# A change to a kernel

A Trainium2 kernel in raw Bass. Each change is traced through the code before it is run; then its result is given, and at the end why.

## The inputs

From the reference program:

~~~python
D_MODEL = 2048
BATCH = 1
SEQ = 256
DEPTH = 1
CHUNK = 64
N_MEM = 256
MIX_WIDTH = D_MODEL
W_A = MIX_WIDTH // 2
G_A = 8
GA_DIM = W_A // G_A
SGU_BLOCK = 128
W_B = MIX_WIDTH - W_A
H_B = 8
DH_B = W_B // H_B
Q_BLOCK = 128
X_HEADS = 4
X_DH = D_MODEL // X_HEADS
D_FF = 5632
EPS = 1e-6
kernel_name = "hybrid_sgu_stickbreak_macaron_block"
_drawn_inputs = setup_inputs
def setup_inputs(seed: int = 0) -> dict:
    key = jax.random.key(seed)
    ks = jax.random.split(key, 32)
    f32 = jnp.float32
    def w(k, shape, fan_in):
        return jax.random.normal(k, shape, f32) * (fan_in ** -0.5)
    def gain(k, shape):
        return 1.0 + 0.05 * jax.random.normal(k, shape, f32)
    L = DEPTH
    return {
        "x": jax.random.normal(ks[0], (BATCH, SEQ, D_MODEL), f32),
        "mem": jax.random.normal(ks[1], (BATCH, N_MEM, D_MODEL), f32),
        "ffn1_norm": gain(ks[2], (L, D_MODEL)),
        "ffn1_w_in": w(ks[3], (L, D_MODEL, 2 * D_FF), D_MODEL),
        "ffn1_w_out": w(ks[4], (L, D_FF, D_MODEL), D_FF),
        "mix_norm": gain(ks[5], (L, D_MODEL)),
        "w_mix_in": w(ks[6], (L, D_MODEL, 2 * W_A + 3 * W_B), D_MODEL),
        "ln_v_gain": gain(ks[7], (L, W_A)),
        "ln_v_bias": 0.02 * jax.random.normal(ks[8], (L, W_A), f32),
        "spatial_w": w(ks[9], (L, G_A, SGU_BLOCK, SGU_BLOCK), SGU_BLOCK),
        "spatial_b": 1.0 + 0.1 * jax.random.normal(ks[10], (L, G_A, SGU_BLOCK), f32),
        "gnorm_a": gain(ks[11], (L, W_A)),
        "gnorm_b": gain(ks[12], (L, W_B)),
        "w_mix_out": w(ks[13], (L, MIX_WIDTH, D_MODEL), MIX_WIDTH),
        "cross_norm": gain(ks[14], (L, D_MODEL)),
        "mem_norm": gain(ks[15], (L, D_MODEL)),
        "w_cq": w(ks[16], (L, D_MODEL, D_MODEL), D_MODEL),
        "w_ckv": w(ks[17], (L, D_MODEL, 2 * D_MODEL), D_MODEL),
        "w_co": w(ks[18], (L, D_MODEL, D_MODEL), D_MODEL),
        "ffn2_norm": gain(ks[19], (L, D_MODEL)),
        "ffn2_w_in": w(ks[20], (L, D_MODEL, 2 * D_FF), D_MODEL),
        "ffn2_w_out": w(ks[21], (L, D_FF, D_MODEL), D_FF),
        "final_norm": gain(ks[22], (D_MODEL,)),
    }
def setup_inputs(seed=0):
    import zlib
    import numpy as np
    out = dict(_drawn_inputs(seed))
    spreads = {}
    factors = {'ln_v_gain': 3.582,
     'ln_v_bias': 8.0,
     'cross_norm': 8.0,
     'mem_norm': 8.0,
     'ffn2_norm': 4.025}
    for name, (base, spread) in spreads.items():
        noise = np.random.default_rng([zlib.crc32(name.encode()), seed]).standard_normal(out[name].shape)
        drawn = base * np.exp(spread * noise) if base else spread * noise
        out[name] = __import__('jax').numpy.asarray(drawn.astype(out[name].dtype))
    for name, factor in factors.items():
        out[name] = (out[name] * factor).astype(out[name].dtype)
    return out
~~~

## The kernel

This version passes the check below. Parts that the changes do not touch are left out, as marked.

~~~python
from contextlib import ExitStack
import concourse.bass as bass
from concourse import mybir
from concourse.alu_op_type import AluOpType as ALU
P = 128
D = 2048
TOK = 256
FF = 5632
W_GROUP = 1024
HEADS_B = 8
EPS = 1e-6
CH = 512
NT = TOK // P
UK = 2
RING = 4
DC = D // CH
KT = D // P
U8 = KT // UK
FKT = FF // P
U22 = FKT // UK
# ... lines 21 to 33 left out
CKV_COLS = [D + CH * c for c in range(DC)] + [CH * c for c in range(DC)]
# ... lines 35 to 45 left out
SQUARES = [("x", DC), ("h1", DC), ("mem", DC), ("ya", 2), ("yb", 2), ("h2", DC), ("h3", DC),
# ... lines 47 to 56 left out
def number(order, name, k=0):
    n = 0
    for other, count in order:
        if other == name:
            return n + k
        n += count
    raise KeyError(name)
def split_number(name, k=0):
    return number([f for f in FILLS if f[0] not in PLAIN_FILLS], name, k)
Y_FILLS = ["ya0", "ya1", "yb0", "yb1"]
Y_AT = [(0, 4), (1, 4), (6, 4), (7, 4)]
H3_AT = [(2, 7), (3, 1), (4, 1)]
Y_GAINS = [GAIN_AT["gnorm_a"], GAIN_AT["gnorm_a"] + 4, GAIN_AT["gnorm_b"], GAIN_AT["gnorm_b"] + 4]
CO_PAIR = ([(0, u) for u in range(U8 - 2)] + [(1, u) for u in range(U8 - 2)]
           + [(0, U8 - 2), (0, U8 - 1), (1, U8 - 2), (1, U8 - 1)])
def ring_distance(u, after_long):
    if u >= RING or not after_long:
        return RING
    return U22 % RING if u < U22 % RING else U22 % RING + RING
def slot_loads(base, slot):
    n, at = 0, 0
    while at < base:
        length = U22 if FFN1_OUT <= at < MIX_IN or at >= FFN2_OUT else U8
        n += len(range(slot, length, RING))
        at += length
    return n
def encoder_block(nc, x, x_cols, mem, mem_cols, gain_cols, ws_cols, ffn1_w_in, ffn1_w_out, w_mix_in,
                  ln_v_gain, ln_v_bias, w_mix_out, w_cq, w_ckv, w_co, ffn2_w_in, ffn2_w_out,
                  final_norm, out):
    f32 = mybir.dt.float32
    f32r = mybir.dt.float32r
    ACT = mybir.ActivationFunctionType
    AX = mybir.AxisListType.X
    ctx = ExitStack()
    with ctx:
        def sb(name, shape, dt=f32, scope=ctx):
            return scope.enter_context(nc.sbuf_tensor(name, shape, dt))
        def sem(name):
# ... lines 95 to 112 stand in the diff
        later = sb("later", [P, P])
        gains = sb("gains", [P, N_GAINS])
        minus_half = sb("minus_half", [P, 8])
        sq = sb("sq", [P, stat("out0"), NT, DC])
        out_sq = sb("out_sq", [P, NT, DC + 1])
        tot = sb("tot", [P, len(STATS), 8])
        rstd = sb("rstd", [P, len(STATS), 8])
        bn = sb("bn", [P, 8, 6])
# ... lines 121 to 126 stand in the diff
            mem_t = sb("mem_t", [P, KT, TOK], f32, region)
        with ExitStack() as region:
            hid_hi = sb("hid_hi", [P, FKT - KT, TOK], f32r, region)
            hid_lo = sb("hid_lo", [P, FKT - KT, TOK], f32r, region)
        with ExitStack() as region:
            qk_t = sb("qk_t", [P, 2 * HEADS_B, TOK], f32, region)
            uv = sb("uv", [P, NT, 2 * W_GROUP], f32, region)
            with ExitStack() as inner:
                vb = sb("vb", [P, NT, W_GROUP], f32, inner)
                z = sb("z", [P, 2, 384], f32, inner)
                sp = sb("sp", [P, 2, 384], f32, inner)
                ex = sb("ex", [P, 2, 384], f32, inner)
                ws_t = sb("ws_t", [P, 8, P], f32, inner)
            with ExitStack() as inner:
                cq_t = sb("cq_t", [P, 4, TOK], f32, inner)
                prob = sb("prob", [P, NT, TOK], f32, inner)
                prob_t = sb("prob_t", [P, NT, TOK], f32, inner)
        mem_k = qk_t
        xs = memq[:].rearrange("p t n -> p (t n)").rearrange("p (b n) -> p b n", n=P)
        bounce = nc.dram_tensor("bounce", (sum(n for _, n in TURNS), TOK, CH), f32, kind="Internal").ap()
        mem_v = uv
        final_gain = row_gain[:].rearrange("p a n -> p (a n)").rearrange("p (a n) -> p a n", a=1)
        acc = ctx.enter_context(nc.psum_tensor("acc", [P, 2 * NT, CH], f32))
        tp = ctx.enter_context(nc.psum_tensor("tp", [P, 4, TOK], f32))
        aux = ctx.enter_context(nc.psum_tensor("aux", [P, 2, CH], f32))
        aux4 = aux[:].rearrange("p a (b n) -> p (a b) n", b=2)
        w_loaded = [sem(f"w_loaded{r}") for r in range(RING)]
        w_hi_done = sem("w_hi_done")
        w_lo_done = sem("w_lo_done")
        w_used = sem("w_used")
        t_full = sem("t_full")
        sent = sem("sent")
        fetched = sem("fetched")
        turned = sem("turned")
        t_hi = sem("t_hi")
        t_read = sem("t_read")
        aux_full = sem("aux_full")
        aux_read = sem("aux_read")
        o_hi = sem("o_hi")
        x_in = [sem(f"x_in{q}") for q in range(DC)]
        first_x_in = sem("first_x_in")
        first_w_in = sem("first_w_in")
        first_hi = sem("first_hi")
        first_lo = sem("first_lo")
        x_t_in = [sem(f"x_t_in{u}") for u in range(U8)]
        mem_t_in = [sem(f"mem_t_in{q}") for q in range(DC)]
        mem_hi = sem("mem_hi")
        mem_lo = sem("mem_lo")
        gains_in = sem("gains_in")
        ln_in = sem("ln_in")
        ws_in = sem("ws_in")
        mem_in = sem("mem_in")
        fin_in = sem("fin_in")
        consts = sem("consts")
        silu_done = sem("silu_done")
        hid_done = sem("hid_done")
        staged = sem("staged")
        gelu_done = sem("gelu_done")
# ... lines 185 to 190 stand in the diff
        v_affine = sem("v_affine")
        ws_done = sem("ws_done")
        ya_done = sem("ya_done")
        qk_done = sem("qk_done")
        z_done = sem("z_done")
        log_done = sem("log_done")
        sp_masked = sem("sp_masked")
        ex_done = sem("ex_done")
        exp_done = sem("exp_done")
        ex_masked = sem("ex_masked")
        yb_done = sem("yb_done")
        cq_done = sem("cq_done")
        nmax_done = sem("nmax_done")
        prob_exp = sem("prob_exp")
        prob_done = sem("prob_done")
        last_ready = sem("last_ready")
        last_done = sem("last_done")
        last_sq = sem("last_sq")
        last_scaled = sem("last_scaled")
        out_act = sem("out_act")
        out_dve = sem("out_dve")
        out_stored = sem("out_stored")
        act_self = sem("act_self")
        dve_self = sem("dve_self")
        pool_self = sem("pool_self")
        block = ctx.enter_context(nc.Block())
        def rate(u, length):
            return len(range(u % RING, length, RING))
        @block.sync
        def _(eng):
            def load(w, index, first, u, after_long=False, wait=True):
                if wait:
                    eng.wait_ge(w_lo_done, first + (u - ring_distance(u, after_long) + 1))
                elif u == 0:
                    eng.dma_start(raw[:, 0, 0], w[0, :, 0:CH]).then_inc(first_w_in, 16)
                    eng.dma_start(raw[:, 0, 1], w[0, :, CH:2 * CH]).then_inc(w_loaded[0], 16)
                    return
                eng.dma_start(raw[:, u % RING].rearrange("p k n -> p (k n)"),
                              w[bass.ds(index, 1)].rearrange("a p n -> p (a n)")
                              ).then_inc(w_loaded[u % RING], 16)
            def send(turn, src, ready, count):
                eng.wait_ge(ready, count)
                eng.dma_start(bounce[bass.ds(turn, 1)].rearrange("a (t p) n -> p (a t) n", p=P), src
                              ).then_inc(sent, 16)
            def fetch(turn, first=False):
# ... lines 236 to 238 left out
                for q in range(4):
                    eng.dma_start(xs[32 * q:32 * q + 32],
                                  bounce[bass.ds(turn, 1), :, q * P:(q + 1) * P].rearrange(
# ... lines 242 to 253 left out
            def load_x_t(u):
                eng.dma_start(x_t[:, UK * u:UK * u + UK], x_cols[:, UK * u:UK * u + UK]
# ... lines 256 to 260 left out
            def ffn_in(w, base, hid, late=None):
                for u in range(U8):
# ... lines 263 to 266 left out
                    load(w, u, base, u, wait=base != FFN1_IN or u >= RING)
                    if base == FFN1_IN:
                        if u + 1 < U8:
                            load_x_t(u + 1)
                        if u >= RING:
                            load_x(u - RING)
                chunk(w, U8, base + U8)
                with eng.Fori(1, FJ) as j:
                    chunk(w, 2 * U8 * j, base + 2 * U8 * j)
                    chunk(w, 2 * U8 * j + U8, base + 2 * U8 * j + U8, first=base == FFN1_IN,
                          late=(number(TURNS, hid) - 1 + j, stage[:], hid_done, silus[base] + j))
            silus = {FFN1_IN: 0, FFN2_IN: FJ}
            def ffn_out(w, base, hid, in_base, name):
                for u in range(U22):
                    if u == U8:
                        send(number(TURNS, hid, FJ - 1), stage[:], hid_done, silus[in_base] + FJ)
# ... lines 283 to 285 left out
                with eng.Fori(1, DC) as n:
                    for u in range(U22):
                        if name is not None and u == U8:
                            send(number(TURNS, name) - 1 + n, stage[:], res_done,
# ... lines 290 to 295 left out
            for c in range(10):
                late = None
                if 6 <= c <= 9:
                    late = (number(TURNS, "qk", c - 6), stage[:], staged, number(STAGED, "qk", c - 6) + 1)
                if c == 6:
                    eng.wait_ge(sq_done, number(SQUARES, "mem", DC - 1) + 1)
                chunk(w_mix_in, U8 * c, MIX_IN + U8 * c, after_long=c == 0, late=late)
            def keys(k):
                return (number(TURNS, f"ck{k}"), stage[:], staged, number(STAGED, "ck", k) + 1)
# ... lines 305 to 325 left out
            def store(t, cols):
                eng.dma_start(out[0, t * P:(t + 1) * P, cols], h[:, t, cols]).then_inc(out_stored, 16)
            for n in range(DC):
                eng.wait_ge(out_act, n + 1)
                store(0, slice(n * CH, n * CH + CH))
            for n in range(2):
                eng.wait_ge(out_dve, n + 1)
                store(1, slice(n * 768, n * 768 + 768))
            eng.wait_ge(out_stored, 16 * (DC + 3))
        @block.gpsimd
        def _(eng):
# ... lines 337 to 355 left out
            def affine(half):
                cols = slice(half * CH, (half + 1) * CH)
                v = uv[:, :, W_GROUP + half * CH:W_GROUP + (half + 1) * CH]
                eng.wait_ge(v_norm, half + 1)
                if half == 0:
                    eng.wait_ge(ln_in, 32)
                for t in range(NT):
                    last = eng.tensor_tensor(v[:, t], v[:, t], row_gain[:, 0, cols], ALU.mult)
                chain(last)
                for t in range(NT):
                    last = eng.tensor_tensor(v[:, t], v[:, t], row_gain[:, 1, cols], ALU.add)
                last.then_inc(v_affine, 1)
            def load_mem(q):
                if q:
                    eng.wait_ge(sq_done, number(SQUARES, "mem", q - 1) + 1)
                eng.dma_start(memq[:], mem[0, :, q * CH:(q + 1) * CH].rearrange("(t p) n -> p t n", p=P)
                              ).then_inc(mem_in, 16)
            rstd_of("x", NT)
            eng.dma_start(row_gain[:, 0], ln_v_gain[0:1, :].broadcast_to([P, W_GROUP])
                          ).then_inc(ln_in, 16)
            eng.dma_start(row_gain[:, 1], ln_v_bias[0:1, :].broadcast_to([P, W_GROUP])
# ... lines 377 to 393 left out
            eng.dma_start(row_gain[:].rearrange("p a n -> p (a n)"),
                          final_norm.rearrange("(a n) -> a n", a=1).broadcast_to([P, D])
# ... lines 396 to 412 left out
        def _(eng):
# ... lines 414 to 416 left out
                ins.then_inc(act_self, 1)
                eng.wait_ge(act_self, steps[0])
            def split(base, n, u, length=U8, after_long=False, wait=True):
                loads = slot_loads(base, u % RING) + u // RING + rate(u, length) * n
                eng.wait_ge(w_loaded[u % RING], 16 * loads + 16)
                if wait:
                    eng.wait_ge(w_used, base + length * n + (u - ring_distance(u, after_long) + 1))
                eng.activation(w_hi[:, u % RING], raw[:, u % RING], ACT.Copy).then_inc(w_hi_done, 1)
            def fill_hi(ready, count, dst, gain=None):
                eng.wait_ge(ready, count)
                if gain is None:
                    eng.activation(dst, tp[:], ACT.Copy).then_inc(t_hi, 1)
                    return
                for i in range(4):
                    last = eng.activation(dst[:, i], tp[:, i], ACT.Copy,
                                          scale=gains[:, bass.ds(gain + i, 1)])
                last.then_inc(t_hi, 1)
            def x_hi(u):
                eng.wait_ge(x_t_in[u], 16)
                for k in range(UK * u, UK * u + UK):
                    last = eng.activation(a_hi[:, k], x_t[:, k], ACT.Copy,
                                          scale=gains[:, GAIN_AT["ffn1_norm"] + k:
                                                      GAIN_AT["ffn1_norm"] + k + 1])
                last.then_inc(t_hi, 1)
            def mem_part_hi(q):
                eng.wait_ge(mem_t_in[q], 16)
                for k in range(4 * q, 4 * q + 4):
                    last = eng.activation(b_hi[:, k], mem_t[:, k], ACT.Copy,
                                          scale=gains[:, GAIN_AT["mem_norm"] + k:
                                                      GAIN_AT["mem_norm"] + k + 1])
                last.then_inc(mem_hi, 1)
            def squares(name, n, src):
                if name != "x" or n > 0:
# ... lines 450 to 458 stand in the diff
            def to_stage(first, acc_at, rs, free, count):
                eng.wait_ge(w_used, first + U8)
                eng.wait_ge(free, count)
                for t in range(NT):
                    last = eng.activation(stage[:, t], acc[:, NT * acc_at + t], ACT.Copy,
                                          scale=rstd[:, stat(rs), t:t + 1])
                last.then_inc(staged, 1)
            def ffn_in(base, rs, gate_first, hid, first_hi):
                def gate(j):
                    for u in range(U8):
                        split(base, 2 * j, u)
                def up(j, hid_dst=None):
                    for u in range(U8):
                        split(base, 2 * j + 1, u)
                        if u == 1 and hid_dst is not None:
                            fill_hi(turned, number(TURNS, hid) + j, hid_dst)
                        if u < DC - 1 and rs == "x" and isinstance(j, int):
                            for q in ((0, 1), (2,), (3,))[u]:
                                eng.wait_ge(x_in[q], 16)
                                squares("x", q, h[:, :, q * CH:(q + 1) * CH])
                        if u == 3:
                            eng.wait_ge(stat_out, stat(rs) + 1)
                            eng.wait_ge(w_used, base + U8 + 2 * U8 * j)
                            if not isinstance(j, int):
                                eng.wait_ge(sent, 16 * number(TURNS, hid) + 16 * j)
                            for t in range(NT):
                                last = eng.activation(stage[:, t], acc[:, t], ACT.Silu,
                                                      scale=rstd[:, stat(rs), t:t + 1])
                            last.then_inc(silu_done, 1)
                gate_first()
                up(0)
                with eng.Fori(1, DC + 1) as j:
                    gate(j)
                    up(j, first_hi[:, bass.ds(4 * j - 4, 4), :])
                with eng.Fori(DC + 1, FJ) as j:
                    gate(j)
                    up(j, hid_hi[:, bass.ds(4 * j - 4 - KT, 4), :])
            def ffn_out(base, hid, name, h_hi, gain):
                for u in range(U22):
                    split(base, 0, u, U22)
                    if u == U8 + 1:
                        fill_hi(turned, number(TURNS, hid, FJ - 1) + 1, hid_hi[:, FKT - KT - 4:FKT - KT])
                with eng.Fori(1, DC) as n:
                    for u in range(U22):
                        split(base, n, u, U22, after_long=True)
                        if u == 4:
                            eng.wait_ge(res_done, number(RESIDUAL, name) + n)
                            squares(name, n - 1, stage[:])
                        if u == U8 + 1 and h_hi is not None:
                            fill_hi(turned, number(TURNS, name) + n,
                                    h_hi[:, bass.ds(4 * n - 4, 4), :], gain - 4 + 4 * n)
# ... lines 510 to 515 left out
            def first_gate_of_x():
                eng.wait_ge(gains_in, 16)
                for u in range(U8):
                    if u == 0:
                        eng.wait_ge(first_x_in, 16)
                        eng.activation(a_hi[:, 0], x_t[:, 0], ACT.Copy, scale=gains[:, 0:1]).then_inc(first_hi, 1)
                        eng.wait_ge(first_w_in, 16)
                        eng.activation(w_hi[:, 0, 0], raw[:, 0, 0], ACT.Copy).then_inc(first_hi, 1)
                        eng.wait_ge(x_t_in[0], 16)
                        eng.activation(a_hi[:, 1], x_t[:, 1], ACT.Copy, scale=gains[:, 1:2]).then_inc(t_hi, 1)
                        eng.wait_ge(w_loaded[0], 16)
                        eng.activation(w_hi[:, 0, 1], raw[:, 0, 1], ACT.Copy).then_inc(w_hi_done, 1)
                        continue
                    x_hi(u)
                    split(FFN1_IN, 0, u, wait=u >= RING)
            ffn_in(FFN1_IN, "x", first_gate_of_x, "hid1", b_hi)
            ffn_out(FFN1_OUT, "hid1", "h1", a_hi, GAIN_AT["mix_norm"])
            for c in range(10):
                first = MIX_IN + U8 * c
                for u in range(U8):
# ... lines 536 to 541 left out
                    if u == 2 and 1 <= c <= 4:
                        eng.wait_ge(mem_in, 16 * c)
                        squares("mem", c - 1, memq[:])
# ... lines 545 to 561 left out
                    if u == 6 and c == 0:
                        fill_hi(t_full, number(PE_FILLS, "h1") + 1, a_hi[:, 3 * 4:4 * 4],
                                GAIN_AT["mix_norm"] + 3 * 4)
            for c in range(2 * DC):
                first = CKV + U8 * c
                for u in range(U8):
# ... lines 568 to 571 left out
                    if (c, u) in Y_AT:
                        q = Y_AT.index((c, u))
                        fill_hi(turned, number(TURNS, Y_FILLS[q]) + 1, a_hi[:, 4 * q:4 * q + 4], Y_GAINS[q])
# ... lines 575 to 589 left out
            def turned_h2_hi(n):
                fill_hi(turned, number(TURNS, "h2", n) + 1, b_hi[:, 4 * n:4 * n + 4],
# ... lines 592 to 601 left out
            def exponentials(head):
                eng.wait_ge(nmax_done, head + 1)
                for t in range(NT):
                    last = eng.activation(prob[:, t], aux4[:, t], ACT.Exp, bias=nmax[:, t:t + 1],
                                          accum_out=esum[:, t:t + 1])
                last.then_inc(prob_exp, 1)
            def head_out_hi(head):
                eng.wait_ge(aux_full, AUX.index(f"o{head}") + 1)
                eng.activation(a_hi[:, 4 * head:4 * head + 4], aux4, ACT.Copy).then_inc(o_hi, 1)
            for c in range(DC):
                for u in range(U8):
# ... lines 613 to 627 left out
                    if u == 6 and c == 0:
                        fill_hi(t_full, number(PE_FILLS, "h2") + 1, b_hi[:, 3 * 4:4 * 4],
                                GAIN_AT["cross_norm"] + 3 * 4)
            def turned_h3_hi(k):
                fill_hi(turned, number(TURNS, "h3", k) + 1, b_hi[:, 4 * k:4 * k + 4],
                        GAIN_AT["ffn2_norm"] + 4 * k)
            for u in range(2 * U8):
                split(CO, 0, u)
                if u == 1:
                    exponentials(2)
                if u == 3:
                    to_stage(CQ + U8 * 3, 1, "h2", t_full, number(PE_FILLS, "cq", 2) + 1)
                if u == 4:
                    head_out_hi(2)
                if u == U8 + 1:
                    exponentials(3)
                if u == U8 + 4:
                    head_out_hi(3)
            for c in range(2, DC):
                for u in range(U8):
                    split(CO, c, u)
                    if u == 3 and c == 2:
                        residual_squares("h3", 0)
                    if u == 4:
                        residual_squares("h3", c - 1)
                    if (c, u) in H3_AT:
                        turned_h3_hi(H3_AT.index((c, u)))
            def first_gate_of_h3():
                for u in range(U8):
                    split(FFN2_IN, 0, u)
                    if (DC, u) in H3_AT:
                        turned_h3_hi(H3_AT.index((DC, u)))
                    if u == 4:
                        residual_squares("h3", DC - 1)
                    if u == 6:
                        fill_hi(t_full, number(PE_FILLS, "h3") + 1, b_hi[:, 12:16], GAIN_AT["ffn2_norm"] + 12)
            ffn_in(FFN2_IN, "h3", first_gate_of_h3, "hid2", a_hi)
# ... lines 665 to 671 stand in the diff
            eng.wait_ge(stat_out, stat("out0") + 1)
            for n in range(DC):
                if n == DC - 1:
                    eng.wait_ge(last_scaled, 1)
                src = stage[:, 0] if n == DC - 1 else h[:, 0, n * CH:(n + 1) * CH]
                eng.activation(h[:, 0, n * CH:(n + 1) * CH], src, ACT.Copy,
                               scale=rstd[:, stat("out0"), 0:1]).then_inc(out_act, 1)
            last_square(1, 0, slice(0, CH // 2))
            last_square(1, 1, slice(CH // 2, CH))
            eng.wait_ge(stat_out, stat("out1") + 1)
            eng.wait_ge(last_scaled, 2)
            chain(eng.activation(h[:, 1, D - CH:D], stage[:, 1], ACT.Copy, scale=rstd[:, stat("out1"), 0:1]))
            eng.dma_start(out[0, P:2 * P, D - CH:D], h[:, 1, D - CH:D]).then_inc(out_stored, 16)
        @block.vector
        def _(eng):
            steps = [0]
            def chain(ins):
                steps[0] += 1
                ins.then_inc(dve_self, 1)
                eng.wait_ge(dve_self, steps[0])
            def split(u, count):
                eng.wait_ge(w_hi_done, count + 1)
                eng.tensor_tensor(w_lo[:, u % RING], raw[:, u % RING], w_hi[:, u % RING].bitcast(f32),
                                  ALU.subtract).then_inc(w_lo_done, 1)
            def fill_lo(split_fill, dst, hi, gain=None):
                eng.wait_ge(t_hi, split_fill + 1)
                if gain is None:
                    eng.tensor_tensor(dst, tp[:], hi.bitcast(f32), ALU.subtract).then_inc(t_read, 1)
                    return
                for i in range(4):
                    last = eng.scalar_tensor_tensor(
                        out=dst[:, i], in0=tp[:, i], scalar=gains[:, bass.ds(gain + i, 1)],
                        in1=hi[:, i].bitcast(f32), op0=ALU.mult, op1=ALU.subtract)
                last.then_inc(t_read, 1)
            def x_lo(u):
                eng.wait_ge(t_hi, split_number("x", u) + 1)
                for k in range(UK * u, UK * u + UK):
                    g = GAIN_AT["ffn1_norm"] + k
                    last = eng.scalar_tensor_tensor(
                        out=a_lo[:, k], in0=x_t[:, k], scalar=gains[:, g:g + 1],
                        in1=a_hi[:, k].bitcast(f32), op0=ALU.mult, op1=ALU.subtract)
                last.then_inc(t_read, 1)
            def mem_part_lo(q):
                eng.wait_ge(mem_hi, q + 1)
                for k in range(4 * q, 4 * q + 4):
                    g = GAIN_AT["mem_norm"] + k
                    last = eng.scalar_tensor_tensor(
                        out=b_lo[:, k], in0=mem_t[:, k], scalar=gains[:, g:g + 1],
                        in1=b_hi[:, k].bitcast(f32), op0=ALU.mult, op1=ALU.subtract)
# ... lines 721 to 728 left out
            def residual(done, acc_at, n, scale=1.0):
                eng.wait_ge(w_used, done)
                cols = h[:, :, bass.ds(CH * n, CH)]
                eng.scalar_tensor_tensor(out=cols, in0=acc[:, bass.ds(NT * acc_at, NT), :], scalar=scale,
                                         in1=cols, op0=ALU.mult, op1=ALU.add).then_inc(res_done, 1)
            def mean_square(name, quarters, width):
                eng.wait_ge(sq_done, number(SQUARES, name, quarters - 1) + 1)
# ... lines 736 to 746 left out
            def ffn_in(base, rs, gate_first, hid, first_hi, first_lo):
                def hidden(j):
                    eng.wait_ge(silu_done, silus[base] + 1 + j)
                    eng.wait_ge(w_used, base + 2 * U8 + 2 * U8 * j)
                    for t in range(NT):
                        last = eng.scalar_tensor_tensor(
                            out=stage[:, t], in0=acc[:, NT + t], scalar=rstd[:, stat(rs), t:t + 1],
                            in1=stage[:, t], op0=ALU.mult, op1=ALU.mult)
# ... lines 755 to 760 left out
                def up(j, hi=None, lo=None):
                    for u in range(U8):
# ... lines 763 to 767 left out
                        if u == 2 and isinstance(j, int) and rs == "x":
                            mean_square("x", DC, D)
                gate_first()
                up(0)
                with eng.Fori(1, DC + 1) as j:
                    gate(j)
                    up(j, first_hi[:, bass.ds(4 * j - 4, 4), :], first_lo[:, bass.ds(4 * j - 4, 4), :])
                with eng.Fori(DC + 1, FJ) as j:
                    gate(j)
                    up(j, hid_hi[:, bass.ds(4 * j - 4 - KT, 4), :],
                       hid_lo[:, bass.ds(4 * j - 4 - KT, 4), :])
                return hidden
            silus = {FFN1_IN: 0, FFN2_IN: FJ}
            def ffn_out(base, hidden, hid, name, hi, lo, gain):
                for u in range(U22):
# ... lines 783 to 787 left out
                    if u == U8 + 1:
                        fill_lo(split_number(hid, FJ - 1), hid_lo[:, FKT - KT - 4:FKT - KT],
                                hid_hi[:, FKT - KT - 4:FKT - KT])
                if name == "out":
                    eng.wait_ge(fin_in, 16)
                with eng.Fori(1, DC) as n:
                    for u in range(U22):
                        split(u, base + U22 * n + u)
                        if u == 3:
# ... lines 797 to 801 left out
                            eng.scalar_tensor_tensor(
                                out=stage[:], in0=acc[:, bass.ds(NT * ((n - 1) % 2), NT), :], scalar=0.5,
                                in1=h[:, :, bass.ds(CH * n - CH, CH)], op0=ALU.mult, op1=ALU.add
                                ).then_inc(res_done, 1)
                        if u == 5:
                            eng.wait_ge(res_done, number(RESIDUAL, name) + n)
                            cols = h[:, :, bass.ds(CH * n - CH, CH)]
                            if hi is not None:
                                eng.tensor_scalar(cols, stage[:], 1.0, None, ALU.mult)
                            for t in range(NT if hi is None else 0):
                                eng.tensor_tensor(cols[:, t:t + 1], stage[:, t:t + 1],
                                                  final_gain[:, :, bass.ds(CH * n - CH, CH)], ALU.mult)
                        if u == U8 and hi is not None:
                            turn_fill(name, n - 1, number(TURNS, name) - 1 + n)
                        if u == U8 + 1 and hi is not None:
                            fill_lo(split_number(name) - 1 + n, lo[:, bass.ds(4 * n - 4, 4), :],
                                    hi[:, bass.ds(4 * n - 4, 4), :], gain - 4 + 4 * n)
            eng.wait_ge(gains_in, 16)
            eng.sem_inc(res_done, 1)
            def first_gate_of_x():
                for u in range(U8):
                    if u == 0:
                        for k, ready in ((0, first_hi), (1, t_hi)):
                            eng.wait_ge(ready, 1)
                            eng.scalar_tensor_tensor(
                                out=a_lo[:, k], in0=x_t[:, k], scalar=gains[:, k:k + 1],
                                in1=a_hi[:, k].bitcast(f32), op0=ALU.mult, op1=ALU.subtract
                                ).then_inc((first_lo, t_read)[k], 1)
                            eng.wait_ge((first_hi, w_hi_done)[k], 2 - k)
                            eng.tensor_tensor(w_lo[:, 0, k], raw[:, 0, k], w_hi[:, 0, k].bitcast(f32),
# ... lines 832 to 835 left out
            hidden = ffn_in(FFN1_IN, "x", first_gate_of_x, "hid1", b_hi, b_lo)
            ffn_out(FFN1_OUT, hidden, "hid1", "h1", a_hi, a_lo, GAIN_AT["mix_norm"])
            def normalise_v(half):
                v = uv[:, :, W_GROUP + half * CH:W_GROUP + (half + 1) * CH]
                k = stat(f"ln{half}")
                eng.wait_ge(gelu_done, half + 1)
# ... lines 842 to 850 left out
            def apply_v(half):
                v = uv[:, :, W_GROUP + half * CH:W_GROUP + (half + 1) * CH]
                k = stat(f"ln{half}")
# ... lines 854 to 861 left out
            def gate_half(half):
                eng.wait_ge(aux_full, AUX.index(f"sgu{half}") + 1)
                eng.wait_ge(gelu_done, 3 + half)
                for g in range(4):
                    u = uv[:, :, (4 * half + g) * P:(4 * half + g + 1) * P]
                    m = aux4[:, g].rearrange("p (t c) -> p t c", t=NT)
                    at = GAIN_AT["spatial_b"] + 4 * half + g
# ... lines 869 to 873 left out
            for c in range(10):
                first = MIX_IN + U8 * c
                for u in range(U8):
# ... lines 877 to 881 left out
                    if u == 1 and c == 7:
                        eng.wait_ge(stat_out, stat("ya") + 1)
                        for t in range(NT):
                            y = uv[:, t, 0:W_GROUP]
                            last = eng.tensor_scalar(y, y, rstd[:, stat("ya"), t:t + 1], None, ALU.mult)
                        last.then_inc(ya_done, 1)
                    if u == 2 and c == 5:
                        mean_square("mem", DC, D)
                    if u == 2 and c == 6:
                        mean_square("ya", 2, W_GROUP)
# ... lines 892 to 899 left out
                    if u == 6 and c == 0:
                        mean_square("h1", DC, D)
                        fill_lo(split_number("h1", 3), a_lo[:, 12:16], a_hi[:, 12:16],
# ... lines 903 to 909 left out
            for c in range(2 * DC):
                first = CKV + U8 * c
                for u in range(U8):
# ... lines 913 to 921 left out
                    if (c, u) in Y_AT:
                        q = Y_AT.index((c, u))
                        fill_lo(split_number(Y_FILLS[q]), a_lo[:, 4 * q:4 * q + 4],
                                a_hi[:, 4 * q:4 * q + 4], Y_GAINS[q])
# ... lines 926 to 962 left out
                    if u == 6 and c == 4:
                        mean_square("yb", 2, W_GROUP)
# ... lines 965 to 967 left out
            def turned_h2_lo(n):
                g = 4 * n
                fill_lo(split_number("h2", n), b_lo[:, g:g + 4], b_hi[:, g:g + 4],
# ... lines 971 to 998 left out
            def head_out_lo(head):
                eng.wait_ge(o_hi, head + 1)
                g = 4 * head
                eng.tensor_tensor(a_lo[:, g:g + 4], aux4, a_hi[:, g:g + 4].bitcast(f32), ALU.subtract
# ... lines 1003 to 1008 left out
            for c in range(DC):
                first = CQ + U8 * c
                for u in range(U8):
# ... lines 1012 to 1026 left out
                    if u == 6 and c == 0:
                        mean_square("h2", DC, D)
                        fill_lo(split_number("h2", 3), b_lo[:, 12:16], b_hi[:, 12:16],
# ... lines 1030 to 1032 left out
            def turned_h3(c, u):
# ... lines 1034 to 1036 left out
                if (c, u) in H3_AT:
                    k = H3_AT.index((c, u))
                    fill_lo(split_number("h3", k), b_lo[:, 4 * k:4 * k + 4],
                            b_hi[:, 4 * k:4 * k + 4], GAIN_AT["ffn2_norm"] + 4 * k)
# ... lines 1041 to 1062 left out
            def first_gate_of_h3():
                for u in range(U8):
# ... lines 1065 to 1068 left out
                    if u == 6:
                        fill_lo(split_number("h3", 3), b_lo[:, 12:16], b_hi[:, 12:16],
                                GAIN_AT["ffn2_norm"] + 12)
                        mean_square("h3", DC, D)
            hidden = ffn_in(FFN2_IN, "h3", first_gate_of_h3, "hid2", a_hi, a_lo)
            ffn_out(FFN2_OUT, hidden, "hid2", "out", None, None, None)
            def last_residual(t, cols):
                c = h[:, t, slice(D - CH + cols.start, D - CH + cols.stop)]
                eng.scalar_tensor_tensor(out=c, in0=acc[:, NT + t, cols], scalar=0.5, in1=c, op0=ALU.mult,
                                         op1=ALU.add).then_inc(last_done, 1)
            def last_scale(t):
                eng.wait_ge(last_done, (1, 3)[t])
                eng.tensor_tensor(stage[:, t], h[:, t, D - CH:D], final_gain[:, 0, D - CH:D], ALU.mult
                                  ).then_inc(last_scaled, 1)
            def last_mean_square(t, parts, squares_done):
                eng.wait_ge(sq_done, number(SQUARES, "out", DC - 2) + 1)
                eng.wait_ge(last_sq, squares_done)
# ... lines 1086 to 1088 left out
                eng.tensor_scalar(tot[:, k, 0:1], tot[:, k, 0:1], 1.0 / D, EPS, ALU.mult, ALU.add
                                  ).then_inc(stat_in, 1)
            eng.wait_ge(last_ready, 1)
            last_residual(0, slice(0, CH))
# ... lines 1093 to 1095 left out
            last_residual(1, slice(0, CH // 2))
            last_residual(1, slice(CH // 2, CH))
# ... lines 1098 to 1100 left out
            for n in range(2):
                cols = slice(n * 768, n * 768 + 768)
                eng.tensor_scalar(h[:, 1, cols], h[:, 1, cols], rstd[:, stat("out1"), 0:1], None, ALU.mult
                                  ).then_inc(out_dve, 1)
        @block.tensor
        def _(eng):
            def products(unit, slot, k_of, acc_at, start, stop):
                eng.wait_ge(w_lo_done, unit + 1)
                for i in range(UK):
                    x_hi, x_lo = k_of(i)
                    for t in range(NT):
                        dst = acc[:, bass.ds(NT * acc_at + t, 1), :]
                        rows = slice(t * P, (t + 1) * P)
                        eng.matmul(dst, x_hi[:, rows], w_hi[:, slot, i], start=start and i == 0,
                                   stop=False)
                        eng.matmul(dst, x_hi[:, rows], w_lo[:, slot, i], start=False, stop=False)
                        last = eng.matmul(dst, x_lo[:, rows], w_hi[:, slot, i], start=False,
                                          stop=stop and i == UK - 1)
                last.then_inc(w_used, 1)
            def unit_d(first, u, hi, lo, acc_at):
                products(first + u, u % RING,
                         lambda i: (hi[:, UK * u + i], lo[:, UK * u + i]), acc_at, u == 0, u == U8 - 1)
# ... lines 1123 to 1127 left out
            def from_stage(k, t):
                return stage[:, t, k * P:(k + 1) * P]
# ... lines 1130 to 1143 left out
            def ffn_out(base, in_base, hi, lo, hid, name):
                def k_tile(k):
                    return (hi[:, k], lo[:, k]) if k < KT else (hid_hi[:, k - KT], hid_lo[:, k - KT])
                def unit(n, u, acc_at):
                    products(base + U22 * n + u, u % RING, lambda i: k_tile(UK * u + i), acc_at,
# ... lines 1149 to 1163 left out
                for u in range(U22 - RING):
                    unit(n, u, n % 2)
                for t in range(NT):
                    rows = slice(t * P, (t + 1) * P)
                    for u in range(U22 - RING, U22):
                        eng.wait_ge(w_lo_done, base + U22 * n + u + 1)
                        for i in range(UK):
                            x_hi, x_lo = k_tile(UK * u + i)
                            dst = acc[:, NT * (n % 2) + t]
                            eng.matmul(dst, x_hi[:, rows], w_hi[:, u % RING, i], start=False, stop=False)
                            eng.matmul(dst, x_hi[:, rows], w_lo[:, u % RING, i], start=False, stop=False)
                            last = eng.matmul(dst, x_lo[:, rows], w_hi[:, u % RING, i], start=False,
                                              stop=u == U22 - 1 and i == UK - 1)
# ... lines 1177 to 1188 left out
            def by_part(u, tiles, x_hi_in, w_hi_in, x_lo_in, w_lo_in):
                def part(x, w, start=False):
                    for k in tiles:
                        for t in range(NT):
                            last = eng.matmul(acc[:, t], x[:, k, t * P:(t + 1) * P], w[:, u, k - UK * u],
# ... lines 1194 to 1197 left out
                part(a_hi, w_hi, start=True)
                eng.wait_ge(*x_lo_in)
                part(a_lo, w_hi)
                eng.wait_ge(*w_lo_in)
                return part(a_hi, w_lo)
            def first_gate_of_x():
                by_part(0, [0], (first_hi, 1), (first_hi, 2), (first_lo, 1), (first_lo, 2))
                by_part(0, [1], (t_hi, 1), (w_hi_done, 1), (t_read, 1), (w_lo_done, 1)).then_inc(w_used, 1)
                for u in range(1, DC):
                    by_part(u, [UK * u, UK * u + 1], (t_hi, u + 1), (w_hi_done, u + 1), (t_read, u + 1),
                            (w_lo_done, u + 1)).then_inc(w_used, 1)
                for u in range(DC, U8):
                    eng.wait_ge(t_read, number(FILLS, "x", u) + 1)
                    unit_d(FFN1_IN, u, a_hi, a_lo, 0)
            ffn_in(FFN1_IN, a_hi, a_lo, first_gate_of_x)
            ffn_out(FFN1_OUT, FFN1_IN, b_hi, b_lo, "hid1", "h1")
            for c in range(10):
# ... lines 1215 to 1223 left out
                for u in range(U8):
                    if c == 0 and u % 2 == 0:
                        eng.wait_ge(t_read, number(FILLS, "h1", u // 2) + 1)
                    unit_d(first, u, a_hi, a_lo, c % 2)
                    if u == 1 and 4 <= c <= 5:
                        half = c - 4
                        eng.wait_ge(v_affine, half + 1)
                        if half == 0:
# ... lines 1232 to 1234 left out
                        for g in range(4):
                            at = W_GROUP + (4 * half + g) * P
                            last = eng.matmul(aux4[:, g].rearrange("p (t c) -> p t c", t=NT),
                                              ws_t[:, 4 * half + g], uv[:, :, at:at + P],
# ... lines 1239 to 1242 left out
            for c in range(2 * DC):
# ... lines 1244 to 1248 left out
                for u in range(U8):
                    if c == 0 and u % 2 == 0:
                        eng.wait_ge(mem_lo, u // 2 + 1)
                    unit_d(first, u, b_hi, b_lo, c % 2)
                    if u == 1 and c < 4:
# ... lines 1254 to 1256 left out
                        for a in range(2):
                            q_t, k_t = qk_t[:, 2 * c + a], qk_t[:, HEADS_B + 2 * c + a]
                            eng.matmul(aux[:, a, 0:TOK], k_t[:, 0:P], q_t, start=True, stop=True)
                            last = eng.matmul(aux[:, a, TOK:384], k_t[:, P:TOK], q_t[:, P:TOK],
                                              start=True, stop=True)
                        last.then_inc(aux_full, 1)
                    if u == 5 and c < 4:
                        eng.wait_ge(sp_masked, c + 1)
                        eng.wait_ge(aux_read, AUX.index(f"cum{c}"))
                        for a in range(2):
                            eng.matmul(aux[:, a, 0:TOK], tri[:], sp[:, a, 0:TOK], start=True, stop=False)
                            eng.matmul(aux[:, a, P:TOK], ones[:], sp[:, a, TOK:384], start=False,
                                       stop=True)
                            last = eng.matmul(aux[:, a, TOK:384], tri[:], sp[:, a, TOK:384], start=True,
                                              stop=True)
                        last.then_inc(aux_full, 1)
                    if u == 7 and c < 4:
# ... lines 1274 to 1277 left out
                        for a in range(2):
                            head = slice((2 * c + a) * P, (2 * c + a + 1) * P)
                            eng.matmul(mixed[:, a, 0], ex[:, a, 0:P], vb[:, 0, head], start=True,
                                       stop=True)
                            eng.matmul(mixed[:, a, 1], ex[:, a, P:TOK], vb[:, 0, head], start=True,
                                       stop=False)
                            last = eng.matmul(mixed[:, a, 1], ex[:, a, TOK:384], vb[:, 1, head],
                                              start=False, stop=True)
                        last.then_inc(aux_full, 1)
            for c in range(DC):
# ... lines 1288 to 1292 left out
                for u in range(U8):
                    if c == 0 and u % 2 == 0:
                        eng.wait_ge(t_read, number(FILLS, Y_FILLS[u // 2]) + 1)
                    unit_d(first, u, a_hi, a_lo, c % 2)
# ... lines 1297 to 1319 left out
            for c in range(DC):
# ... lines 1321 to 1325 left out
                for u in range(U8):
                    if c == 0 and u % 2 == 0:
                        eng.wait_ge(t_read, number(FILLS, "h2", u // 2) + 1)
                    unit_d(first, u, b_hi, b_lo, c % 2)
# ... lines 1330 to 1340 left out
            for pos, (c, u) in enumerate(CO_PAIR):
# ... lines 1342 to 1345 left out
                products(CO + pos, pos % RING,
                         lambda i: (a_hi[:, UK * u + i], a_lo[:, UK * u + i]), c, u == 0, u == U8 - 1)
# ... lines 1348 to 1357 left out
            for c in range(2, DC):
                eng.wait_ge(res_done, number(RESIDUAL, "h3", c - 2) + 1)
                for u in range(U8):
                    unit_d(CO + U8 * c, u, a_hi, a_lo, c % 2)
            def first_gate_of_h3():
                eng.wait_ge(res_done, number(RESIDUAL, "h3", 2) + 1)
                for u in range(U8):
                    if u % 2 == 0:
                        eng.wait_ge(t_read, number(FILLS, "h3", u // 2) + 1)
                    unit_d(FFN2_IN, u, b_hi, b_lo, 0)
                    if u == 2:
                        fill_h("h3", "h3", DC - 1)
            ffn_in(FFN2_IN, b_hi, b_lo, first_gate_of_h3)
            ffn_out(FFN2_OUT, FFN2_IN, a_hi, a_lo, "hid2", "out")
def k_tiles(a):
    return a.reshape(-1, P, a.shape[-1]).transpose(1, 0, 2)
def lay_out(inputs):
# ... lines 1375 to 1385 left out
    def units(name, places):
# ... lines 1387 to 1390 left out
        w = w[:, order].reshape(-1, UK, P, w.shape[1])
        return np.stack([w[u, :, :, col:col + CH].transpose(1, 0, 2).reshape(P, UK * CH)
                         for col, u in places])
    def chunks(cols, length=U8):
        return [(col, u) for col in cols for u in range(length)]
# ... lines 1396 to 1416 left out
def kernel(**inputs):
# ... lines 1418 to 1427 left out
    out = nc.dram_tensor("out_h", (1, TOK, D), mybir.dt.float32, kind="ExternalOutput").ap()
# ... lines 1429 to 1431 left out
~~~

## The check

Each version is built for the chip and then run in the instruction-level simulator with its race detector on. The run must end, and the outputs must be finite and agree with the reference within bounds. A version can fail by a data race, a semaphore race, a deadlock, NaN or inf, wrong values, a read of memory that it has not written, or a refusal by the build. The simulator fills memory that was never written with NaN and refuses most reads of bytes that still belong to an earlier tile.

## Change 1, to the kernel above

~~~diff
--- before.py
+++ after.py
@@ -95,18 +95,6 @@
             return ctx.enter_context(nc.semaphore(name))
         def stat(name):
             return STATS.index(name)
-        h = sb("h", [P, NT, D])
-        a_hi = sb("a_hi", [P, KT, TOK], f32r)
-        a_lo = sb("a_lo", [P, KT, TOK], f32r)
-        b_hi = sb("b_hi", [P, KT, TOK], f32r)
-        b_lo = sb("b_lo", [P, KT, TOK], f32r)
-        raw = sb("raw", [P, RING, UK, CH])
-        w_hi = sb("w_hi", [P, RING, UK, CH], f32r)
-        w_lo = sb("w_lo", [P, RING, UK, CH], f32r)
-        stage = sb("stage", [P, NT, CH])
-        memq = sb("memq", [P, NT, CH])
-        junk = sb("junk", [P, NT, CH])
-        row_gain = sb("row_gain", [P, 2, W_GROUP])
         ident = sb("ident", [P, P])
         tri = sb("tri", [P, P])
         ones = sb("ones", [P, P])
@@ -121,6 +109,19 @@
         mv = sb("mv", [P, 8, 2])
         nmax = sb("nmax", [P, NT])
         esum = sb("esum", [P, NT])
+        sb("gap", [P, 24])
+        h = sb("h", [P, NT, D])
+        a_hi = sb("a_hi", [P, KT, TOK], f32r)
+        a_lo = sb("a_lo", [P, KT, TOK], f32r)
+        b_hi = sb("b_hi", [P, KT, TOK], f32r)
+        b_lo = sb("b_lo", [P, KT, TOK], f32r)
+        raw = sb("raw", [P, RING, UK, CH])
+        w_hi = sb("w_hi", [P, RING, UK, CH], f32r)
+        w_lo = sb("w_lo", [P, RING, UK, CH], f32r)
+        stage = sb("stage", [P, NT, CH])
+        memq = sb("memq", [P, NT, CH])
+        row_gain = sb("row_gain", [P, 2, W_GROUP])
+        junk = sb("junk", [P, CH])
         with ExitStack() as region:
             x_t = sb("x_t", [P, KT, TOK], f32, region)
         with ExitStack() as region:
@@ -185,6 +186,7 @@
         val_done = sem("val_done")
         res_done = sem("res_done")
         sq_done = sem("sq_done")
+        half_squared = sem("half_squared")
         stat_in = sem("stat_in")
         stat_out = sem("stat_out")
         v_norm = sem("v_norm")
@@ -450,9 +452,10 @@
                     eng.wait_ge(sq_done, number(SQUARES, name) + n)
                 for t in range(NT):
                     sums = out_sq[:, t] if name == "out" else sq[:, stat(name), t]
-                    last = eng.activation(junk[:, t], src[:, t], ACT.Square,
-                                          accum_out=sums[:, bass.ds(n, 1)])
-                last.then_inc(sq_done, 1)
+                    if t:
+                        eng.wait_ge(half_squared, number(SQUARES, name) + n + 1)
+                    eng.activation(junk[:], src[:, t], ACT.Square, accum_out=sums[:, bass.ds(n, 1)]
+                                   ).then_inc((half_squared, sq_done)[t], 1)
             def residual_squares(name, n):
                 eng.wait_ge(res_done, number(RESIDUAL, name) + n + 1)
                 squares(name, n, h[:, :, bass.ds(CH * n, CH)])
@@ -665,7 +668,9 @@
             ffn_out(FFN2_OUT, "hid2", "out", None, None)
             def last_square(t, half, cols):
                 eng.wait_ge(last_done, (1, 2, 3)[t + half])
-                eng.activation(junk[:, t, cols], h[:, t, slice(D - CH + cols.start, D - CH + cols.stop)],
+                if t + half:
+                    eng.wait_ge(last_sq, t + half)
+                eng.activation(junk[:, cols], h[:, t, slice(D - CH + cols.start, D - CH + cols.stop)],
                                ACT.Square, accum_out=out_sq[:, t, DC - 1 + half:DC + half]
                                ).then_inc(last_sq, 1)
             last_square(0, 0, slice(0, CH))
~~~

### Trace

1. The hunks, in order.
   - Hunk 1 removes the allocations of `h`, `a_hi`, `a_lo`, `b_hi`, `b_lo`, `raw`, `w_hi`, `w_lo`, `stage`, `memq`, `junk` and `row_gain` from the front of the SBUF list.
   - Hunk 2 puts them back after `esum`, behind an unused `gap` of [P, 24]. `row_gain` now precedes `junk`, and `junk` shrinks from [P, NT, CH] to [P, CH].
   - Hunk 3 adds the semaphore `half_squared`.
   - Hunk 4 rewrites the loop of `squares` on ScalarE. Both token halves write one `junk`, t = 0 increments `half_squared` and t = 1 increments `sq_done`.
   - Hunk 5 makes `last_square` write `junk[:, cols]` and wait on `last_sq` when `t + half` is non-zero.

2. Hunks 1 and 2, names and space. Every removed name comes back with the same shape and dtype except `junk`. All are created before `final_gain`, `xs` and the engine bodies use them. Per partition, `junk` goes from 2 * 512 * 4 = 4096 bytes to 2048, and `gap` adds 24 * 4 = 96. The net is 1952 bytes less, so a kernel that fitted has slightly more room. `sb("gap", ...)` drops its return value, but the tensor was entered in `ctx` and holds its bytes; nothing reads it.

3. Do the overlaid regions still overlay in the same way? `x_t`, `mem_t`, `hid_hi`/`hid_lo` and `qk_t`/`uv` are each opened in their own `ExitStack` after all of the `ctx` tensors in SBUF. They still share one base, now behind `junk`, and keep their relative offsets. No permanent SBUF tensor is allocated after the regions in the printed lines. An alias that existed before exists now between the same pairs, and the sharing of bytes in the overlay is unchanged.

4. Start alignment and bounds. The Trainium skill's SBUF page asks for a start at a multiple of the element size. Every printed tensor is made of 4-byte elements, and the 96-byte gap keeps that. The printed accesses to the moved tensors index inside their shapes, for example `final_gain`, which covers 2 * 1024 columns of `row_gain`. Adjacency to the old neighbour is not used by these lines.

5. Hunk 3. The list has roughly a hundred semaphores with the arrays included, against the 256 on the core, of which some are reserved. One more fits, and it has a single producer, ScalarE.

6. Hunk 4, the shapes. `src[:, t]` must have CH columns to match `junk[:]`. For "x" it is `h[:, :, q * CH:(q + 1) * CH]`, for "mem" `memq[:]`, for "h1" and "out" `stage[:]`, and for residuals `h[:, :, bass.ds(CH * n, CH)]`: all [P, 512] per t. The old target `junk[:, t]` was also [P, 512], so unseen callers meet the same shape.

7. Hunk 4, the counts. Each call increments `half_squared` once and `sq_done` once. The new wait is `number(SQUARES, name) + n + 1`.
   - First call, "x", n = 0: t = 0 raises `half_squared` to 1, and t = 1 waits for 1.
   - "x", n = 3: entry waits for `sq_done` >= 3, t = 0 raises `half_squared` to 4, and t = 1 waits for 4.
   - "h1", loop n = 1, called with n - 1 = 0: `number` is 4; entry waits for `sq_done` >= 4, and t = 1 waits for 5. At loop n = 3 the wait is for 7.
   - "mem" starts at 8. At c = 1, t = 1 waits for 9; at c = 4, for 12.
   - "h3", with ya 2, yb 2 and h2 4 before it, starts at 20. Its first call waits for 21 and its last for 24.
   - "out" starts at 24; its three loop calls wait for 25, 26 and 27.

   The value with a register `n` has the form that the entry wait already uses.

8. Could the count fall behind because some `sq_done` increment comes from outside `squares`? Then t = 1 would hang. The printed lines increment `sq_done` only there. The calls for "ya", "yb", "h2" and the last "h1" lie in left-out lines, so that point rests on what is printed. The entry wait at `number(SQUARES, name) + n` shows a strictly sequential count over the whole list.

9. Is the shared `junk` ordered between t = 0 and t = 1? The increment of `half_squared` is attached to the first activation, so it fires on completion, and the second activation issues only after that. Between calls, entry waits for the previous call's `sq_done`, raised by its t = 1 activation. The chain over `junk` is therefore closed by semaphores at both links.

10. Does `sq_done` still promise both halves' sums? Before, the t = 1 activation carried it with t = 0 in front in the same queue. Now t = 1 begins only after `half_squared` shows t = 0 complete. A reader such as `mean_square`, waiting on `sq_done`, sees both columns, and the promise is stricter than before.

11. Can the new wait cross another engine? ScalarE waits on its own issued activation, which needs nothing further from DVE, PE or a DMA. It always completes, so no cycle is added. Neighbours such as `split` and `fill_hi` are only delayed, and their semaphores keep their values.

12. Hunk 5, by hand.
    - `last_square(0, 0, 0:512)`: waits `last_done` >= 1, has no new wait, writes `junk[:, 0:512]`, and raises `last_sq` to 1.
    - `last_square(1, 0, 0:256)`: waits `last_done` >= 2 and `last_sq` >= 1, and writes columns 0 to 255. The overwrite follows a completed first write.
    - `last_square(1, 1, 256:512)`: waits `last_done` >= 3 and `last_sq` >= 2, and writes columns 256 to 511. It too follows the first write.

    `last_mean_square` also reads `last_sq`, whose increments are unchanged.

13. The one unwaited link: "out" n = 2, t = 1 wrote all of `junk`, and `last_square(0, 0)` has no `sq_done` wait. Formerly the t = 0 half of that call wrote the very bytes that `last_square(0, 0)` rewrites, so this dependency is now carried by t = 1.
    What orders it? That call sits at u == 4 of n = 3. After it ScalarE issues `split` for u = 5 to 21, each raising `w_hi_done`; the DVE `split` waits for `w_hi_done`, the PE waits for `w_lo_done`, and DVE waits for `last_ready` before `last_residual` raises `last_done`. The skill's PSUM page calls ScalarE's queue strict FIFO. The setter of `last_ready` lies in left-out lines, but it must follow PE products for `last_residual` to read `acc`. Seventeen later activations, each waited for by absolute count, separate the two writes. The route leaves ScalarE behind t = 1 as much as behind t = 0.

14. Other users of `junk`: no other printed line names it. A left-out user with a `[:, t]` index would break on the new rank, but none is visible and the unseen parts are declared untouched.

15. Weighing. No fault was found. The riskiest new access is t = 1's write to the shared `junk[:]`, closed by `eng.wait_ge(half_squared, number(SQUARES, name) + n + 1)`. Next is the `last_square(0, 0)` write of step 13, ordered through the `w_hi_done` to `last_done` path. What remains uncertain is the unseen callers and how the detector credits that path. The forecast is that the version runs to the end with unchanged values.

Verdict before the run: it passes the check (chance of passing: 88 in 100).

### Result

The version passed the check. It also gave the right result on a Trainium2 chip.

## Why change 1 passed

A near version was refused by the build:

~~~text
AssertionError: ran out of SBUF while allocating tensor hid_lo (dt.float32r[128, 28, 256]); need 28672B, have 28640B (base=200704, top=229344)
  line 1430, in kernel: encoder_block(nc, *args, out)
  line 131, in encoder_block: hid_lo = sb("hid_lo", [P, FKT - KT, TOK], f32r, region)
  line 93, in sb: return scope.enter_context(nc.sbuf_tensor(name, shape, dt))
~~~

From that version to this one:

~~~diff
--- before.py
+++ after.py
@@ -121,6 +121,6 @@
         stage = sb("stage", [P, NT, CH])
         memq = sb("memq", [P, NT, CH])
-        junk = sb("junk", [P, NT, CH])
         row_gain = sb("row_gain", [P, 2, W_GROUP])
+        junk = sb("junk", [P, CH])
         with ExitStack() as region:
             x_t = sb("x_t", [P, KT, TOK], f32, region)
@@ -187,4 +187,5 @@
         res_done = sem("res_done")
         sq_done = sem("sq_done")
+        half_squared = sem("half_squared")
         stat_in = sem("stat_in")
         stat_out = sem("stat_out")
@@ -452,7 +453,8 @@
                 for t in range(NT):
                     sums = out_sq[:, t] if name == "out" else sq[:, stat(name), t]
-                    last = eng.activation(junk[:, t], src[:, t], ACT.Square,
-                                          accum_out=sums[:, bass.ds(n, 1)])
-                last.then_inc(sq_done, 1)
+                    if t:
+                        eng.wait_ge(half_squared, number(SQUARES, name) + n + 1)
+                    eng.activation(junk[:], src[:, t], ACT.Square, accum_out=sums[:, bass.ds(n, 1)]
+                                   ).then_inc((half_squared, sq_done)[t], 1)
             def residual_squares(name, n):
                 eng.wait_ge(res_done, number(RESIDUAL, name) + n + 1)
@@ -667,5 +669,7 @@
             def last_square(t, half, cols):
                 eng.wait_ge(last_done, (1, 2, 3)[t + half])
-                eng.activation(junk[:, t, cols], h[:, t, slice(D - CH + cols.start, D - CH + cols.stop)],
+                if t + half:
+                    eng.wait_ge(last_sq, t + half)
+                eng.activation(junk[:, cols], h[:, t, slice(D - CH + cols.start, D - CH + cols.stop)],
                                ACT.Square, accum_out=out_sq[:, t, DC - 1 + half:DC + half]
                                ).then_inc(last_sq, 1)
~~~

The version was most exposed on space. The near version keeps `junk = sb("junk", [P, NT, CH])`, 2 * 512 * 4 = 4096 bytes per partition. Its build stops at `hid_lo`, which needs 28672 bytes and has 229344 - 200704 = 28640, so it is 32 short. `sb("gap", [P, 24])` stands outside the differing lines and costs 96 bytes.

`junk = sb("junk", [P, CH])` takes 2048 bytes. The base falls to 198656, 30688 bytes remain and `hid_lo` fits with 2016 over. `hid_hi` and `hid_lo` together (57344) are the largest printed region; `qk_t`, `uv` and the first inner set total 54272. The fitting rule comes from the message. The SBUF page's figure of about 208 KiB usable is consistent with the message's top of 229344 if the message's base counts the 16 KiB of DMA scratch (229344 - 16384 = 212960); the message does not say so.

Halving `junk` makes both token halves write the same bytes. `eng.wait_ge(half_squared, number(SQUARES, name) + n + 1)` and `eng.wait_ge(last_sq, t + half)` order those writes by code. The shared `junk` without these waits was not run.

The trace in hindsight. The deciding step is 2: its net of 1952 bytes less (2048 - 96) matches the message. Without the gap, 28736 bytes would have been free, 64 over the need; the gap alone overshoots by 32.

Step 5 is loose: "roughly a hundred semaphores with the arrays included" is 79 in the printed list, 80 with `half_squared`; the conclusion that one more fits holds.

The counts of steps 7 and 12 recount correctly, though the 24 for "out" assumes that it follows "h3" in a list whose end is left out. Steps 8, 13 and 14 also rest on left-out lines: the other `squares` calls, the setter of `last_ready`, other users of `junk`. The pass settles these for the simulator; the correct result on the chip agrees.

To carry over. When a change adds even a small SBUF tensor and shrinks a scratch buffer, net the bytes per partition against the largest overlaid region. Then check that every pair of writes now sharing the scratch is ordered by a semaphore or, within one engine, by an explicit drain.
